# A change to a kernel

A Trainium2 kernel in Tile. Each change is traced through the code before it is run; then its result is given, and at the end why.

## The inputs

From the reference program:

~~~python
D_MODEL = 1024
BATCH = 1
SEQ = 128
DEPTH = 2
DEC_BATCH = 1
DEC_SEQ = 1024
PAST_LEN = 128
GRID_W = 64
MLA_HEADS = 8
Q_LORA = 256
KV_LORA = 128
QK_NOPE = 64
QK_ROPE = 32
V_HEAD = 64
QK_HEAD = QK_NOPE + QK_ROPE
MLA_W = MLA_HEADS * V_HEAD
CONV_W = 256
CONV_GROUPS = 4
RET_HEADS = 4
RET_DK = 64
RET_DV = 64
RET_W = RET_HEADS * RET_DV
RET_CHUNK = 128
MIX_W = MLA_W + CONV_W + RET_W
IN_COLS = Q_LORA + KV_LORA + QK_ROPE + 3 * CONV_W + 2 * RET_HEADS * RET_DK + 2 * RET_W
FFN_HIDDEN = ((8 * D_MODEL // 3 + 255) // 256) * 256
Q_BLOCK = 128
ROPE_THETA = 10000.0
EPS = 1e-6
kernel_name = "hybrid_mla_conv_retention_dit_step"
_drawn_inputs = setup_inputs
def setup_inputs(seed: int = 0) -> dict:
    key = jax.random.key(seed)
    ks = jax.random.split(key, 25)
    f32 = jnp.float32
    def nrm(k, shape, scale=1.0):
        return jax.random.normal(k, shape, f32) * scale
    def gain(k, shape):
        return 1.0 + 0.05 * jax.random.normal(k, shape, f32)
    p = 1.0 - jnp.power(2.0, -5.0 - jnp.arange(RET_HEADS, dtype=f32))
    decay_logit = jnp.log(p) - jnp.log1p(-p)
    return {
        "x_prompt": nrm(ks[0], (BATCH, SEQ, D_MODEL)),
        "x_sample": nrm(ks[1], (DEC_BATCH, DEC_SEQ, D_MODEL)),
        "cache_ckv": nrm(ks[2], (DEC_BATCH, DEPTH, PAST_LEN, KV_LORA)),
        "cache_kpe": nrm(ks[3], (DEC_BATCH, DEPTH, PAST_LEN, QK_ROPE)),
        "state_ret": nrm(ks[4], (DEC_BATCH, DEPTH, 2, RET_HEADS, RET_DK, RET_DV), 0.1),
        "c": nrm(ks[5], (DEC_BATCH, D_MODEL)),
        "c_ctx": nrm(ks[6], (D_MODEL,)),
        "ada_w": nrm(ks[7], (DEPTH, D_MODEL, 6 * D_MODEL), 0.3 * D_MODEL ** -0.5),
        "ada_b": nrm(ks[8], (DEPTH, 6 * D_MODEL), 0.01),
        "norm1_g": gain(ks[9], (DEPTH, D_MODEL)),
        "norm2_g": gain(ks[10], (DEPTH, D_MODEL)),
        "w_in": nrm(ks[11], (DEPTH, D_MODEL, IN_COLS), D_MODEL ** -0.5),
        "q_norm_g": gain(ks[12], (DEPTH, Q_LORA)),
        "kv_norm_g": gain(ks[13], (DEPTH, KV_LORA)),
        "w_q_up": nrm(ks[14], (DEPTH, Q_LORA, MLA_HEADS * QK_HEAD), Q_LORA ** -0.5),
        "w_kv_up": nrm(ks[15], (DEPTH, KV_LORA, MLA_HEADS * (QK_NOPE + V_HEAD)), KV_LORA ** -0.5),
        "q_head_norm_g": gain(ks[16], (DEPTH, QK_HEAD)),
        "k_head_norm_g": gain(ks[17], (DEPTH, QK_HEAD)),
        "conv_w": nrm(ks[18], (DEPTH, 3, CONV_W), 3 ** -0.5),
        "ret_decay_fwd": decay_logit[None, :] + nrm(ks[19], (DEPTH, RET_HEADS), 0.1),
        "ret_decay_bwd": decay_logit[None, :] + nrm(ks[20], (DEPTH, RET_HEADS), 0.1),
        "w_o": nrm(ks[21], (DEPTH, MIX_W, D_MODEL), MIX_W ** -0.5),
        "w_ffn_gate": nrm(ks[22], (DEPTH, D_MODEL, FFN_HIDDEN), D_MODEL ** -0.5),
        "w_ffn_up": nrm(ks[23], (DEPTH, D_MODEL, FFN_HIDDEN), D_MODEL ** -0.5),
        "w_ffn_down": nrm(ks[24], (DEPTH, FFN_HIDDEN, D_MODEL), FFN_HIDDEN ** -0.5),
    }
def setup_inputs(seed=0):
    import zlib
    import numpy as np
    out = dict(_drawn_inputs(seed))
    spreads = {}
    factors = {'cache_ckv': 8.0,
     'cache_kpe': 8.0,
     'state_ret': 8.0,
     'norm2_g': 4.689,
     'q_norm_g': 8.0,
     'q_head_norm_g': 8.0,
     'k_head_norm_g': 8.0}
    for name, (base, spread) in spreads.items():
        noise = np.random.default_rng([zlib.crc32(name.encode()), seed]).standard_normal(out[name].shape)
        drawn = base * np.exp(spread * noise) if base else spread * noise
        out[name] = __import__('jax').numpy.asarray(drawn.astype(out[name].dtype))
    for name, factor in factors.items():
        out[name] = (out[name] * factor).astype(out[name].dtype)
    return out
~~~

## The kernel

This version passes the check below. Parts that the changes do not touch are left out, as marked.

~~~python
from contextlib import ExitStack
import concourse.bass as bass
import concourse.tile as tile
from concourse import mybir
from concourse._compat import with_exitstack
F32 = mybir.dt.float32
F32R = mybir.dt.float32r
AF = mybir.ActivationFunctionType
ALU = mybir.AluOpType
AX = mybir.AxisListType
P = 128
L = 2
KD = 8
T = 1152
CH = 384
ORDER = (1, 2, 0)
HW = 288
HORDER = (1, 0)
NTT = 9
NH = 8
HID = 22
NP = HID // 2
DOWN = ((2, 3, 4, 5, 6), (7, 8, 9, 10, 11), (12, 13, 14, 15), (16, 17, 18, 19, 20), (21, 0, 1))
CORD = (2, 1, 0)
EPS = 1e-6
SCALE = 96.0 ** -0.5
NS, NW = 32, 12
IN_FM = ["rk0", "rk1", "rq0", "rq1", "rg0", "rg1", "q0", "q1", "kv",
         "gc0", "xi0", "gb0", "gc1", "xi1", "gb1"]
MAGIC = 0x5F3759DF
CT, CM, CB, RX = 0.7, 1.4, 0.7, 0.5
RA, RB, LEAD = 1.3, 1.0, 14
def segs(c):
    if c == 0:
        return [(0, 128, 0), (128, 384, 1)]
    return [(c * CH, (c + 1) * CH, 1)]
def span(c):
    return (c * CH, CH) if isinstance(c, int) else c
def subs(w):
    return [min(o, w - P) for o in range(0, w, P)]
COLS = [[[(0, 64, 0, 0), (128, 352, 64, 1)], [(64, 128, 0, 0), (352, 576, 64, 1)]],
        [[(576, 864, 0, 1)], [(864, 1152, 0, 1)]]]
NSP = [[(0, 352), (352, 224)], [(576, 288), (864, 288)]]
class Net:
    def __init__(self, ctx, tc, a, o):
        self.tc, self.nc, self.a, self.o = tc, tc.nc, a, o
        pool = lambda n, **k: ctx.enter_context(tc.tile_pool(name=n, **k))
        self.cp = pool("const", bufs=1)
        self.sp = pool("slots", bufs=NS)
        self.wp = pool("weights", bufs=2)
        self.tp = pool("temps", bufs=8)
        self.mp = pool("small", bufs=2)
        self.pm = pool("ps_mm", bufs=3, space=bass.MemoryType.PSUM)
        self.px = pool("ps_ax", bufs=5, space=bass.MemoryType.PSUM)
        self.n = 0
        self.after = None
        self.fin = None
        self.ready = []
    def _nm(self, s):
        self.n += 1
        return f"{s}_{self.n}"
    def S(self, name, shape=(P, T), dt=F32):
        return self.sp.tile(list(shape), dt, tag="S", name=self._nm(name))
    def Tt(self, name, shape=(P, CH), dt=F32):
        return self.tp.tile(list(shape), dt, tag="T", name=self._nm(name))
    def sm(self, name, shape, dt=F32, bufs=2):
        return self.mp.tile(list(shape), dt, tag=name, name=self._nm(name), bufs=bufs)
    def C(self, name, shape, dt=F32):
        return self.cp.tile(list(shape), dt, tag=name, name=self._nm(name))
    def mm(self, shape=(P, CH)):
        return self.pm.tile(list(shape), F32, tag="mm", name=self._nm("mm"))
    def ax(self, shape=(P, 512)):
        return self.px.tile(list(shape), F32, tag="ax", name=self._nm("ax"))
    def order(self):
        q = []
        for l in range(L):
            q += [("in", l, i) for i in range(len(IN_FM))]
            q += [("woa", l, m) for m in range(8)] + [("wob", l, j) for j in range(2)]
            q += [("wo", l, m) for m in range(8)]
            q += [("dn", l, g, m) for g in list(range(len(DOWN))) + [len(DOWN) - 1] for m in range(KD)]
        self.queue = q
        self.qpos = 0
    def wsrc(self, key):
        a = self.a
        k, l = key[0], key[1]
        if k == "in":
            return a["w_in_fm"][l, key[2]], 1024
        if k == "woa":
            return a["w_o"][l, key[2]][:, :768], 768
        if k == "wo":
            return a["w_o"][l, key[2]], 1024
        if k == "wob":
            return a["w_ob"][l, key[2]], 1024
        if k == "dn":
            n = len(DOWN[key[2]]) * P
            c = sum(map(len, DOWN[:key[2]])) * KD * P + key[3] * n
            return a["w_down"][l, :, c:c + n], n
        raise KeyError(key)
    def prep_next(self):
        if self.qpos >= len(self.queue):
            return
        key = self.queue[self.qpos]
        self.qpos += 1
        got = self.split(*self.wsrc(key))
        self.ready.append((key, got))
    def Wv(self, shape):
        n = 1
        for i in shape[1:]:
            n *= i
        names = "abc"[:len(shape) - 1]
        t = self.W()[:, :n]
        return t.rearrange(f"p ({' '.join(names)}) -> p {' '.join(names)}", **dict(zip(names[1:], shape[2:])))
    def split(self, src, n):
        raw = self.W()[:, :n]
        self.load(raw, src)
        if n <= 512:
            w = self.W(F32R)
            return self.hilo(raw, w[:, :n], w[:, 512:512 + n])
        return self.hilo(raw, self.W(F32R)[:, :n], self.W(F32R)[:, :n])
    def prep_unit(self, l, name, p, W):
        V = self.nc.vector
        t = lambda: self.Tt("r", (P, 512))
        a1, b1, a2, b2 = (t() for _ in range(4))
        for j, r in enumerate(((a1, b1), (a2, b2))):
            for i in range(2):
                self.load(r[i], self.a["w_" + name][l, 2 * p + j][:, 512 * i:512 * i + 512])
        yield
        def op(n, raw):
            w = self.W(F32R)
            W[n] = self.hilo(raw, w[:, 0:512], w[:, 512:1024])
        op("A11", a1)
        yield
        op("A12", b1)
        yield
        op("A22", b2)
        V.tensor_tensor(b2, a2, b2, op=ALU.add)
        yield
        op("S1", b2)
        V.tensor_tensor(a2, a1, a2, op=ALU.subtract)
        yield
        op("S3", a2)
        V.tensor_tensor(b2, b2, a1, op=ALU.subtract)
        yield
        op("S2", b2)
        V.tensor_tensor(b1, b1, b2, op=ALU.subtract)
        yield
        op("S4", b1)
        yield
    def load(self, dst, src):
        if self.after is None:
            return self.nc.sync.dma_start(out=dst, in_=src)
        with self.tc.issue_after(self.after):
            return self.nc.sync.dma_start(out=dst, in_=src)
    def W(self, dt=F32):
        return self.wp.tile([P, 1024], dt, tag="W", name=self._nm("W"), bufs=NW)
    def hilo(self, raw, hi, lo):
        self.nc.scalar.copy(hi, raw)
        self.nc.gpsimd.tensor_tensor(lo, raw, hi.bitcast(F32), op=ALU.subtract)
        return hi, lo
    def get(self, key, ahead=1):
        while not self.ready or (len(self.ready) <= ahead and self.qpos < len(self.queue)):
            self.prep_next()
        k, got = self.ready.pop(0)
        assert k == key, (k, key)
        return got
    def mm3(self, ps, terms, first=True, last=True):
        n = len(terms)
        for i, (wh, wl, xh, xl) in enumerate(terms):
            self.nc.tensor.matmul(ps, wh, xh, start=first and i == 0, stop=False)
            self.nc.tensor.matmul(ps, wh, xl, start=False, stop=False)
            self.nc.tensor.matmul(ps, wl, xh, start=False, stop=last and i == n - 1)
    def rsq(self, ms, shape):
        V = self.nc.vector
        y, t = self.sm("rsy", shape), self.sm("rst", shape)
        yi = y.bitcast(mybir.dt.int32)
        V.tensor_scalar(yi, ms.bitcast(mybir.dt.int32), 1, None, ALU.logical_shift_right)
        V.tensor_scalar(yi, yi, -1, MAGIC, ALU.mult, ALU.add)
        for _ in range(3):
            V.tensor_tensor(t, y, y, op=ALU.mult)
            V.scalar_tensor_tensor(t, t, -0.5, ms, ALU.mult, ALU.mult)
            V.scalar_tensor_tensor(y, t, 1.5, y, ALU.add, ALU.mult)
        return y
    def rms_sum(self, pc, sq, first, last, t0=0):
        pc = pc.rearrange("p a b -> p (a b)")
        ss = subs(sq.shape[1])
        for j, o in enumerate(ss):
            self.nc.tensor.matmul(pc, sq[:, o:o + P], self.unit[:, t0 + j, :pc.shape[1]],
                                  start=first and j == 0, stop=last and j == len(ss) - 1)
    def rms_bcast(self, pc, inv):
        return self.rms_rows(self.rms_rsq(pc, inv), pc.shape[2])
    def rms_rsq(self, pc, inv):
        n = pc.shape[1] * pc.shape[2]
        ms = self.sm("rsm", (P, n))
        self.nc.vector.tensor_scalar(ms, pc.rearrange("p a b -> p (a b)"), inv, EPS, ALU.mult, ALU.add)
        return self.rsq(ms, (P, n))
    def rms_rows(self, y, heads=1, width=CH):
        nc = self.nc
        R = self.ax()[:, :width]
# ... lines 199 to 226 left out
    def v(self, name, l):
        o, n = VEC[name]
        return self.vec[:, o + l * n:o + (l + 1) * n]
    def ada_start(self):
        nc = self.nc
        o, n = VEC["cond"]
        cond = self.vec[:, o:o + 16].rearrange("p (k i) -> p k i", i=2)
        self.sil = self.C("sil", (P, KD, 32))
        nc.gpsimd.memset(self.sil, 0.0)
        nc.scalar.activation(self.sil[:, :, 0:2], cond, AF.Silu)
        self.mod = [self.C(f"mod{l}", (P, 6, KD, 2)) for l in range(L)]
        self.ab = [self.C(f"ab{l}", (P, 2, KD, 2)) for l in range(L)]
    def ada_work(self, l, gs):
        nc = self.nc
        for g in gs:
            ps = self.ax()
            for k0 in range(0, KD, 2):
                ws = []
                for i in range(4):
                    w = self.W().rearrange("p (n m) -> p n m", n=2)
                    self.load(w, self.a["ada_w"][l, g, k0 + i // 2, :, 2 * (i % 2):2 * (i % 2) + 2, :])
                    ws.append(w)
                for _ in range(6):
                    yield
                for k in range(k0, k0 + 2):
                    for j in range(4):
                        nc.tensor.matmul(ps[32 * j:32 * j + 32, :], self.sil[:, k, :], ws[2 * (k - k0) + j // 2][:, j % 2],
                                         start=(k == 0), stop=(k == KD - 1))
                for _ in range(4):
                    yield
            self.ada_cols(l, g, ps)
            yield
# ... lines 259 to 276 left out
    def ada_half(self, e, ks):
        nc = self.nc
        ws = []
        for k in ks:
            w = self.S("aw", (P, 2, 512))
            i = self.load(w, self.a["ada_w"][0, 0, k, :, e::2, :])
            ws.append(w)
        self.after = i.ins
        return ws
    def ada_half_mm(self, ps, ws, ks=range(KD)):
        nc = self.nc
        for k in ks:
            for j in range(2):
                i = 32 * (2 * (k % 2) + j)
                nc.tensor.matmul(ps[i:i + 32, :], self.sil[:, k, :], ws[k][:, j], start=(k < 2), stop=(k >= KD - 2))
    def ada_half_cols(self, e, ps):
# ... lines 293 to 300 left out
        mod = self.mod[0]
        hs = slice(4 * e, 4 * e + 4)
        ab = self.v("ada_b", 0)[:, 0:16].rearrange("p (j h f) -> p h f j", j=2, h=2)[:, e]
        nc.vector.tensor_tensor(mod[:, 0:2, hs].rearrange("p j f i -> p f j i"), pc,
                                ab.unsqueeze(3).to_broadcast([P, 4, 2, 2]), op=ALU.add)
        nc.vector.scalar_tensor_tensor(self.ab[0][:, 0, hs], mod[:, 1, hs], 1.0,
                                       self.v("norm1", 0)[:, hs].unsqueeze(2).to_broadcast([P, 4, 2]), ALU.add, ALU.mult)
    def tick(self, n=1):
        for _ in range(n):
            next(self.side, None)
    def norm_alloc(self, n=KD):
        hi = [self.S("hh", dt=F32R) for _ in range(n)]
        lo = [self.S("hl", dt=F32R) for _ in range(n)]
        return hi, lo
    def norm_sq(self, x, c, engs=None):
        out = []
        for _ in self.norm_sq_steps(x, c, out, engs):
            pass
        return out[0]
    def norm_sq_steps(self, x, c, out, engs=None):
# ... lines 321 to 324 left out
        for k in range(KD):
# ... lines 326 to 329 left out
            else:
                (engs or (nc.vector, nc.gpsimd))[k % 2].tensor_tensor(sqs[k % 2], sqs[k % 2], t, op=ALU.add)
            if k == KD - 1:
                nc.vector.tensor_tensor(sqs[0], sqs[0], sqs[1], op=ALU.add)
                out.append(sqs[0])
            yield
    def norm_sum(self, sq):
        pc = self.ax((P, len(subs(sq.shape[1])), 1))
        self.rms_sum(pc, sq, True, True)
        return pc
    def norm_scale(self, sqs):
        return self.rms_bcast(self.norm_sum(sqs), 1.0 / 1024)
    def norm_rest(self, l, w, x, h, c, pc):
        self.norm_apply(l, w, x, h, c, self.rms_bcast(pc, 1.0 / 1024))
    def norm_apply(self, *args):
        for _ in self.norm_apply_steps(*args):
            pass
    def norm_apply_steps(self, l, w, x, h, c, y, ks=range(KD)):
        nc = self.nc
        s = slice(c * CH, (c + 1) * CH)
        for k in ks:
            t = self.Tt("xn")
            lo = h[1][k]
            for t0, t1, i in segs(c):
                A, B = self.ab[l][:, w, k, i:i + 1], self.mod[l][:, 3 * w, k, i:i + 1]
# ... lines 355 to 365 left out
    def fm(self, w, x, nk, c, ps, k0=0, k1=None):
        wh, wl = w
        s = slice(c * CH, (c + 1) * CH)
        k1 = nk if k1 is None else k1
        self.mm3(ps, [(wh[:, k * P:(k + 1) * P], wl[:, k * P:(k + 1) * P], x[0][k][:, s], x[1][k][:, s])
                      for k in range(k0, k1)], k0 == 0, k1 == nk)
    def decays(self, l):
# ... lines 373 to 376 left out
        V = nc.vector
# ... lines 378 to 469 left out
        def normed(c, y):
            cs = slice(c * CH, (c + 1) * CH)
            for p in range(2):
                r = self.rms_rows(y[:, 6 * p:6 * p + 6], 2)
                nc.vector.tensor_tensor(out[p][:, cs], out[p][:, cs], r, op=ALU.mult)
                nc.vector.tensor_tensor(out[p][:, cs], out[p][:, cs], rg[p][:, cs], op=ALU.mult)
                if c == 2:
                    mix[2 + p] = self.spill(out[p])
                yield
# ... lines 479 to 527 left out
    def in_start(self, l):
        nc, a = self.nc, self.a
        R = {}
# ... lines 531 to 558 left out
    def rk_tiles(self, l, R):
        i = len(R["rk"])
        if i < 2:
            R["rk"].append(self.S("rk"))
            R.setdefault("wrk", []).append(self.get(("in", l, i), ahead=1 - i))
    def rk_out(self, R, i, c, ps):
        self.nc.scalar.mul(R["rk"][i][:, c * CH:(c + 1) * CH], ps, 0.125)
    def tm_out(self, R, n, ps):
        nc = self.nc
        nc.scalar.copy(R["kpe"][:, n, :], ps[:, 0:32])
        for j in range(2):
            nc.vector.tensor_copy(R["rvt"][j][:, n, :], ps[:, 32 + j * P:32 + (j + 1) * P])
    def in_first(self, x, ya, R, load_x):
# ... lines 572 to 590 left out
        self.fm(R["wrk"][0], h, KD, a, pr[0], 0, 4)
        yb = self.rms_rsq(self.norm_sum(sb), 1.0 / 1024)
        self.fm(R["wrk"][1], h, KD, a, pr[1], 0, 4)
        yb = self.rms_rows(yb)
        self.norm_apply(0, 0, x, h, b, yb, half[0])
        pm = self.ax()
        self.ada_half_mm(pm, w1)
# ... lines 598 to 602 left out
        for i in range(2):
            self.fm(R["wrk"][i], h, KD, a, pr[i], 4, KD)
            self.rk_out(R, i, a, pr[i])
            if i == 0:
                self.norm_apply(0, 0, x, h, b, yb, half[1])
        for n, ps in zip(tms, pt):
            self._tm(ps, h, sl(n), R["tw"], half[1])
# ... lines 610 to 621 left out
    def in_proj(self, l, h, R, ticks):
# ... lines 623 to 627 left out
        def step(n):
            for _ in range(n):
                while bg and next(bg[0], bg) is bg:
                    bg.pop(0)
        yc = {}
        for i in range(2, len(IN_FM)):
            name = IN_FM[i]
            kind, j = name[:2], int(name[2]) if name[2:] else int(name[1]) if name[1:].isdigit() else 0
            w = self.get(("in", l, i))
            if kind in ("rq", "rg", "gc"):
                dst = self.S(name)
# ... lines 639 to 701 left out
    def spill(self, t):
        d = self.tc.dram_tile([P, T], F32, name=self._nm("spill"))
        self.nc.sync.dma_start(out=d, in_=t)
        return d
    def _tm(self, ps, h, s, tw, ks=range(KD)):
        nc = self.nc
        for k in ks:
            th, tl = tw[k // 3][0][:, k % 3], tw[k // 3][1][:, k % 3]
            nc.tensor.matmul(ps, h[0][k][:, s], th, start=(k == 0), stop=False)
            nc.tensor.matmul(ps, h[0][k][:, s], tl, start=False, stop=False)
            nc.tensor.matmul(ps, h[1][k][:, s], th, start=False, stop=(k == KD - 1))
    def conv_u(self, gc, u, ps, c):
        cs = slice(c * CH, (c + 1) * CH)
        self.nc.vector.tensor_tensor(u[:, cs], gc[:, cs], ps, op=ALU.mult)
    def conv_y(self, l, j, u, y):
        nc = self.nc
        o, _ = VEC["conv"]
        w = [self.vec[:, o + l * 6 + t * 2 + j:o + l * 6 + t * 2 + j + 1] for t in range(3)]
        nc.scalar.activation(y, u, AF.Copy, scale=w[1])
        for a, b in ((0, P), (P, T)):
            nc.vector.scalar_tensor_tensor(y[:, a + 1:b], u[:, a:b - 1], w[0], y[:, a + 1:b], ALU.mult, ALU.add)
            nc.vector.scalar_tensor_tensor(y[:, a:b - 1], u[:, a + 1:b], w[2], y[:, a:b - 1], ALU.mult, ALU.add)
    def gain_split(self, ps, g, hi, lo):
        self.nc.scalar.activation(hi, ps, AF.Copy, scale=g)
        self.nc.vector.scalar_tensor_tensor(lo, ps, g, hi.bitcast(F32), ALU.mult, ALU.subtract)
    def lat_sum(self, ps, pc, first, last, t0, more=None):
        sq = self.Tt("lsq")
        self.nc.scalar.activation(sq, ps, AF.Square)
        if more is not None:
            self.nc.vector.tensor_tensor(sq, sq, more, op=ALU.add)
        self.rms_sum(pc, sq, first, last, t0)
# ... lines 733 to 761 left out
        def fold(dst, gg):
            for i in range(2):
                for half in range(2):
                    nc.vector.tensor_tensor(
                        dst[:, i, :, half * 16:half * 16 + 16], cs[:, i],
                        gg[:, half * 16:half * 16 + 16].unsqueeze(1).to_broadcast([P, 8, 16]), op=ALU.mult)
# ... lines 768 to 784 left out
    def rope(self, x, tab, out=None):
        nc = self.nc
        out = x if out is None else out
        sh = [P, 4, x.shape[2], 32]
        t1, t2 = self.Tt("rp1", sh), self.Tt("rp2", sh)
        nc.vector.tensor_tensor(t1, x, tab[:, 0].unsqueeze(2).to_broadcast(sh), op=ALU.mult)
        nc.vector.tensor_tensor(t2, x, tab[:, 1].unsqueeze(2).to_broadcast(sh), op=ALU.mult)
        nc.vector.tensor_tensor(out[:, :, :, 0:16], t1[:, :, :, 0:16], t2[:, :, :, 16:32], op=ALU.subtract)
        nc.vector.tensor_tensor(out[:, :, :, 16:32], t2[:, :, :, 0:16], t1[:, :, :, 16:32], op=ALU.add)
    def rope_steps(self, x, tab):
        V = self.nc.vector
        sh = [P, 4, x.shape[2], 32]
        t1, t2 = self.Tt("rp1", sh), self.Tt("rp2", sh)
        V.tensor_tensor(t1, x, tab[:, 0].unsqueeze(2).to_broadcast(sh), op=ALU.mult)
        V.tensor_tensor(t2, x, tab[:, 1].unsqueeze(2).to_broadcast(sh), op=ALU.mult)
        yield
        V.tensor_tensor(x[:, :, :, 0:16], t1[:, :, :, 0:16], t2[:, :, :, 16:32], op=ALU.subtract)
        V.tensor_tensor(x[:, :, :, 16:32], t2[:, :, :, 0:16], t1[:, :, :, 16:32], op=ALU.add)
        yield
    def pair_weights(self, l, p, R):
        if ("w", p) not in R:
            raw = self.W()[:, :640]
            self.nc.sync.dma_start(out=raw, in_=self.a["w_qkv"][l, p])
            R["w", p] = self.S("qwh", (P, 640), F32R), self.S("qwl", (P, 640), F32R)
            self.hilo(raw, *R["w", p])
        return R["w", p]
    def pair_prep(self, l, p, R):
# ... lines 812 to 824 left out
        def tm(t, i):
            if i == 0:
                return pr[:, (0 if t is q else 2):(2 if t is q else 4), :]
            b = min((i - 1) // 4, 1)
            return t[b][:, i - 1 - 4 * b]
# ... lines 830 to 857 left out
        V, G = nc.vector, nc.gpsimd
# ... lines 859 to 886 left out
    def attn_tile(self, p, R):
        if ("attn", p) not in R:
            R["attn", p] = self.S("attn")
        return R["attn", p]
# ... lines 891 to 936 left out
    def gains(self, l):
        o, _ = VEC["ghead"]
        return self.vec[0:96, o + 2 * l:o + 2 * l + 1], self.vec[0:96, o + 2 * l + 1:o + 2 * l + 2]
# ... lines 940 to 1018 left out
    def finish(self):
        if self.fin is not None:
            self.fin()
        self.fin = None
# ... lines 1023 to 1041 left out
    def attention(self, l, R, x):
        mix = R["mix"]
        A = R["A"] = []
        self.pair_weights(l, 1, R)
        def heads():
            for h in range(1, NH):
                while h > 1 and ("ready", h // 2) not in R or h > self.head_lim:
                    yield 0
                yield from self.head_prep(l, h, R)
        def pairs():
            for p in range(1, 4):
                yield from self.pair_prep(l, p, R)
                if p < 3:
                    self.pair_weights(l, p + 1, R)
                yield
                yield
                R["ready", p] = True
                yield from self.prompt(l, p, R)
            while self.head_lim < 7:
                yield
            yield from self.mix_load(mix, range(6), A)
        hs, ps = heads(), pairs()
        acc = [0.0, 0.0]
        for h in range(NH):
            self.head_lim = h
            while ("T", h) not in R:
                if not next(hs):
                    next(ps)
            if h == NH - 1:
                while len(self.ready) < 2:
                    self.prep_next()
            self.head_lim = h + 1
            for kt, _ in enumerate(self.head_main(l, h, R)):
# ... lines 1075 to 1078 left out
                while acc[0] > 0:
                    w = next(hs, 0)
                    if w == 0:
                        acc[1] += acc[0] * RX
# ... lines 1083 to 1089 left out
    def mix_split(self, raw):
        out = [None, None]
        for H in HORDER:
            t = self.S("mh", (P, 2, 2 * HW), F32R)
            out[H] = t[:, 0], t[:, 1]
            for c in range(2):
                s = slice(c * HW, (c + 1) * HW)
                src = raw[:, 2 * HW * H + c * HW:2 * HW * H + (c + 1) * HW]
                self.nc.scalar.copy(t[:, 0, s], src)
                self.nc.vector.tensor_tensor(t[:, 1, s], src, t[:, 0, s].bitcast(F32), op=ALU.subtract)
        return out
    def mix_load(self, mix, js, A):
        for j in js:
            while mix[j] is None:
                yield
            raw = self.S("mr")
            self.nc.sync.dma_start(out=raw, in_=mix[j])
            A.append(self.mix_split(raw))
            yield
    def resid(self, x, m, ps, l, j, c):
        for t0, t1, i in segs(c):
            self.nc.vector.scalar_tensor_tensor(
                x[m][:, t0:t1], ps[:, t0 - c * CH:t1 - c * CH], self.mod[l][:, j, m, i:i + 1], x[m][:, t0:t1],
                ALU.mult, ALU.add)
    def w_o(self, l, R, x):
        A = R["A"]
        def group(ws, ts, H, m, c):
            ps = (self.ax if c else self.mm)((P, HW))
            s = slice(c * HW, (c + 1) * HW)
            self.mm3(ps, [(wh, wl, t[H][0][:, s], t[H][1][:, s]) for (wh, wl), t in zip(ws, ts)])
            self.resid_half(x, m, ps, l, 2, H, c)
        def rows(w, n):
            return [tuple(v[:, k * P:(k + 1) * P] for v in w) for k in range(n)]
        def first(H):
            for m in range(KD):
                w = self.get(("woa", l, m))
                for c in range(2):
                    group(rows(w, 6), A, H, m, c)
                    self.finish()
            for p in (2, 3):
                A.append(self.mix_split(R["attn", p]))
            ws = [self.get(("wob", l, j), ahead=1 - j) for j in range(2)]
            for m in range(KD):
                for c in range(2):
                    group([tuple(v[:, m * P:(m + 1) * P] for v in w) for w in ws], A[6:], H, m, c)
                if m > KD - 3:
                    self.prep_next()
                yield
        def other(H):
            for m in range(KD):
                w = self.get(("wo", l, m), ahead=1 if m < KD - 1 else 0)
                for c in range(2):
                    group(rows(w, 8), A, H, m, c)
                yield
        return lambda H: first(H) if H == HORDER[0] else other(H)
    def resid_half(self, x, m, ps, l, j, H, c):
        a = 2 * HW * H + HW * c
        cols = [(0, P, 0, 0), (P, HW, P, 1)] if a == 0 else [(a, a + HW, 0, 1)]
        for t0, t1, p0, i in cols:
            self.nc.vector.scalar_tensor_tensor(
                x[m][:, t0:t1], ps[:, p0:p0 + t1 - t0], self.mod[l][:, j, m, i:i + 1], x[m][:, t0:t1],
                ALU.mult, ALU.add)
    def boundary(self, tail, l, x, h, head):
        inv = 1.0 / 1024
        a, b, c = CORD
        sa, sb, sc = [], [], []
        qa, qb, qc = (self.norm_sq_steps(x, i, o) for i, o in ((a, sa), (b, sb), (c, sc)))
        na = iter(())
        for i, m in tail:
            if i == a:
                next(qa)
                continue
            next(qb)
            next(qc)
            if m == 0:
                y = self.rms_rsq(self.norm_sum(sa[0]), inv)
            elif m == 1:
                na = self.norm_apply_steps(l, 0, x, h, a, self.rms_rows(y))
            else:
                next(na)
        for _ in na:
            pass
        yb = self.rms_rsq(self.norm_sum(sb[0]), inv)
        head(a, 0)
        yb = self.rms_rows(yb)
        head(a, 1)
        self.norm_apply(l, 0, x, h, b, yb)
        head(a, 2)
        yc = self.rms_rsq(self.norm_sum(sc[0]), inv)
        head(a, 3)
        yc = self.rms_rows(yc)
        head(b, 0)
        head(b, 1)
        self.norm_apply(l, 0, x, h, c, yc)
        head(b, 2)
        head(b, 3)
        for i in range(4):
            head(c, i)
    def half_sq(self, x, H, out):
        g = [self.norm_sq_steps(x, s, out) for s in NSP[H]]
        for _ in zip(*g):
            yield
    def half_rsq(self, H, sqs):
        out = []
        for n, sq in enumerate(sqs):
            y = self.rms_rsq(self.norm_sum(sq), 1.0 / 1024)
            k = self.sm(f"yh{H}{n}", (P, 3), bufs=1)
            self.nc.vector.tensor_copy(k[:, :y.shape[1]], y)
            out.append(k)
        return out
    def half_apply(self, l, x, H, ys, h):
        nc = self.nc
        R = [self.rms_rows(y, 1, w) for y, (_, w) in zip(ys, NSP[H])]
        ab, mod = self.ab[l][:, 1], self.mod[l][:, 3]
        for kp in range(4):
            b = self.S("hb", (P, 4, HW))
            for e in range(2):
                k = kp + 4 * e
                for c in range(2):
                    for t0, t1, p0, i in COLS[H][c]:
                        n = 0 if t1 <= NSP[H][1][0] else 1
                        o = t0 - NSP[H][n][0]
                        nc.vector.scalar_tensor_tensor(b[:, (1 - c, 2 + c)[e], p0:p0 + t1 - t0], x[k][:, t0:t1],
                                                       ab[:, k, i:i + 1], R[n][:, o:o + t1 - t0], ALU.mult, ALU.mult)
                v = b[:, 2 * e:2 * e + 2]
                for lo, hi, i in ((0, 64, 0), (64, HW, 1)) if H == 0 else ((0, HW, 1),):
                    nc.scalar.activation(v[:, :, lo:hi], v[:, :, lo:hi], AF.Identity, bias=mod[:, k, i:i + 1])
            t = self.S("ht", (P, 4, HW))
            B12, B11, B21, B22 = (b[:, i] for i in range(4))
            V = nc.vector
            V.tensor_tensor(t[:, 0], B12, B11, op=ALU.subtract)
            V.tensor_tensor(t[:, 1], B22, t[:, 0], op=ALU.subtract)
            V.tensor_tensor(t[:, 2], B22, B12, op=ALU.subtract)
            V.tensor_tensor(t[:, 3], B21, t[:, 1], op=ALU.subtract)
            th, tl = self.hilo(t, self.S("hth", (P, 4, HW), F32R), self.S("htl", (P, 4, HW), F32R))
            if kp % 2 == 0:
                X, Y, Z = (self.S(n, (P, 4, HW), F32R) for n in ("hx", "hy", "hz"))
                bh, bl = [(X, 0), (X, 1), (X, 2)], [(Y, 0), (Y, 1), (Y, 2)]
                cuts = [(1, 4, X[:, 0:3], Y[:, 0:3])]
            else:
                bh, bl = [(X, 3), (Z, 0), (Z, 1)], [(Y, 3), (Z, 2), (Z, 3)]
                cuts = [(1, 2, X[:, 3:4], Y[:, 3:4]), (2, 4, Z[:, 0:2], Z[:, 2:4])]
            for i0, i1, hi, lo in cuts:
                nc.scalar.copy(hi, b[:, i0:i1])
                V.tensor_tensor(lo, b[:, i0:i1], hi.bitcast(F32), op=ALU.subtract)
            ops = {f"T{i + 1}": (th[:, i], tl[:, i]) for i in range(4)}
            for n, (xh, ih), (xl, il) in zip(("B11", "B21", "B22"), bh, bl):
                ops[n] = (xh[:, ih], xl[:, il])
            h.append(ops)
            yield
    def gate_up(self, W, h, first=False):
        nc, V = self.nc, self.nc.vector
        out = self.S("gu", (P, 4, HW))
        c11, c12, c21, c22 = (out[:, i] for i in range(4))
        u = [self.Tt("u", (P, 2, HW)) for _ in range(2)]
        m1, u2, t5, t7 = (u[i // 2][:, i % 2] for i in range(4))
        add = lambda o, x, ps: V.tensor_tensor(o, x, ps, op=ALU.add)
        def p1(ps):
            nc.scalar.copy(m1, ps)
        def p7(ps):
            add(t7, u2, ps)
            add(c22, t5, ps)
        todo = [("A11", "B11", p1), ("A12", "B21", lambda ps: add(c11, m1, ps)), ("S2", "T2", lambda ps: add(u2, m1, ps)),
                ("S1", "T1", lambda ps: add(t5, u2, ps)), ("S3", "T3", p7), ("S4", "B22", lambda ps: add(c12, t5, ps)),
                ("A22", "T4", lambda ps: add(c21, t7, ps))]
        n = 4 if first else 1
        for i0 in [0] + list(range(n, 7)):
            some = todo[i0:i0 + (n if i0 == 0 else 1)]
            ps = [(self.mm if (i0 + i) % 2 else self.ax)((P, HW)) for i in range(len(some))]
            for k in range(4):
                d = slice(k * P, (k + 1) * P)
                for p, (a, b, _) in zip(ps, some):
                    self.mm3(p, [(W[a][0][:, d], W[a][1][:, d], *h[k][b])], k == 0, k == 3)
            for p, (_, _, done) in zip(ps, some):
                done(p)
            for _ in some:
                yield None
        yield out
    def hidden(self, l, hs, units, prep, beside, gd):
        nc = self.nc
        prods = [(u, n) for u in range(len(units)) for n in ("gate", "up")]
        g = {}
        for i, (u, n) in enumerate(prods):
            p, halves = units[u]
            W, nxt = prep[i][0], prep[i + 1][1] if i + 1 < len(prods) else iter(())
            side = beside.get(u, iter(()))
            t = 0
            for _ in prep[i][1]:
                pass
            next(nxt, None)
            for H in halves:
                for o in self.gate_up(W, hs[H], i == 0):
                    if o is not None:
                        break
                    t += 1
                    if len(halves) == 1 or t not in (1, 3, 6, 8, 10, 12, 14):
                        next(nxt, None)
                    if t % 3 == 0 or u:
                        next(side, None)
                if n == "gate":
                    nc.scalar.activation(o, o, AF.Silu)
                    g[H] = o
                    continue
                v = g.pop(H)
                for jj in range(2):
                    s = slice(2 * jj, 2 * jj + 2)
                    nc.vector.tensor_tensor(v[:, s], v[:, s], o[:, s], op=ALU.mult)
                if p not in gd:
                    gd[p] = self.tc.dram_tile([P, 2, T], F32, name=self._nm("gd"))
                if H == 0:
                    w = v.rearrange("p (j c) n -> p j c n", j=2)
                    for t0, n0, p0 in ((0, 64, 0), (128, 224, 64)):
                        for jj in range(2):
                            d = gd[p][:, jj, t0:t0 + 2 * n0].rearrange("p (c n) -> p c n", c=2)
                            nc.sync.dma_start(out=d, in_=w[:, jj, :, p0:p0 + n0])
                else:
                    nc.sync.dma_start(out=gd[p][:, :, 576:1152], in_=v.rearrange("p (j c) n -> p j (c n)", j=2))
            if n == "up":
                for _ in side:
                    pass
            if i == len(prods) - 2:
                self.prep_next()
    def g_load(self, gd, tiles, out, chunks):
        nc = self.nc
        for t in tiles:
            raw = self.S("gr")
            nc.sync.dma_start(out=raw, in_=gd[t // 2][:, t % 2, :])
            hi, lo = self.S("gh", dt=F32R), self.S("gl", dt=F32R)
            out.append((hi, lo))
            for s in [slice(c * CH, (c + 1) * CH) for c in chunks] or [slice(0, T)]:
                nc.scalar.copy(hi[:, s], raw[:, s])
                nc.vector.tensor_tensor(lo[:, s], raw[:, s], hi[:, s].bitcast(F32), op=ALU.subtract)
            yield
    def down(self, l, x, xd, gd, first, out):
        g = first
        for gi in range(len(DOWN) - 1):
            nxt = []
            ld = self.g_load(gd, DOWN[gi + 1], nxt, ())
            for m in range(KD):
                w = self.get(("dn", l, gi, m))
                if gi == 0:
                    for k in range(m + 1 if m else 0, min(m + 2, KD)):
                        self.nc.sync.dma_start(out=x[k], in_=xd[:, k, :])
                for c in range(3):
                    self.down_mm(l, x, w, g, m, c)
                    if gi or m > 3:
                        self.tick(2)
                if gi or m > 1:
                    next(ld, None)
            for _ in ld:
                pass
            g = nxt
        def tail():
            for cs in (CORD[:1], CORD[1:]):
                for m in range(KD):
                    w = self.get(("dn", l, len(DOWN) - 1, m), ahead=1 if cs[0] == CORD[0] or m < KD - 2 else 0)
                    for c in cs:
                        self.down_mm(l, x, w, g, m, c)
                        if out is not None:
                            s = slice(c * CH, (c + 1) * CH)
                            self.nc.sync.dma_start(out=out[:, m, s], in_=x[m][:, s])
                    yield cs[0], m
        return tail()
    def down_mm(self, l, x, w, g, m, c):
        ps = self.mm()
        s = slice(c * CH, (c + 1) * CH)
        self.mm3(ps, [(w[0][:, j * P:(j + 1) * P], w[1][:, j * P:(j + 1) * P], hi[:, s], lo[:, s])
                      for j, (hi, lo) in enumerate(g)])
        self.resid(x, m, ps, l, 5, c)
    def mixer(self, l, x, o_tail):
        a, b = HORDER
        sa, sb = [], []
        for _ in zip(o_tail(a), self.half_sq(x, a, sa)):
            pass
        hs = {a: [], b: []}
        qb = self.half_sq(x, b, sb)
        units = [(0, (a,))] + [(p, (a, b)) for p in range(1, NP)] + [(0, (b,))]
        prep = []
        for p, _ in units:
            for n in ("gate", "up"):
                W = {}
                prep.append((W, self.prep_unit(l, n, p, W)))
        ga = None
        for m, _ in enumerate(o_tail(b)):
            next(prep[0][1], None)
            if m == 0:
                ya = self.half_rsq(a, sa)
                ga = self.half_apply(l, x, a, ya, hs[a])
            else:
                next(ga, None)
            next(qb)
        for _ in qb:
            pass
        yb = self.half_rsq(b, sb)
        xd = self.tc.dram_tile([P, KD, T], F32, name=self._nm("xmid"))
        for k in range(KD):
            self.nc.sync.dma_start(out=xd[:, k, :], in_=x[k])
        gd = {}
        first = []
        ld = self.g_load(gd, DOWN[0], first, CORD)
        self.hidden(l, hs, units, prep, {0: self.half_apply(l, x, b, yb, hs[b]), len(units) - 1: ld}, gd)
        x = [self.S("x") for _ in range(KD)]
        if l + 1 < L:
            self.side = self.ada_work(l + 1, range(3))
        return x, self.down(l, x, xd, gd, first, self.o["yT"] if l == L - 1 else None)
    def run(self):
        nc, a = self.nc, self.a
        self.order()
        self.consts()
        self.ada_start()
        x = [self.S("x") for _ in range(KD)]
        def load_x(c):
            s = slice(c * CH, (c + 1) * CH)
            for k in range(KD):
                self.load(x[k][:, s], a["xT"][:, k, s])
        load_x(ORDER[0])
        self.side = iter(())
        y = self.norm_scale(self.norm_sq(x, ORDER[0]))
        ya = self.S("ya", (P, CH))
        nc.scalar.copy(ya, y)
        w0 = self.ada_half(0, range(4))
        self.R = self.in_start(0)
        w0 += self.ada_half(0, range(4, KD))
        pm = self.ax()
        self.ada_half_mm(pm, w0)
        self.ada_half_cols(0, pm)
        tail = None
        spill = a["xT"]
        for l in range(L):
            if l == 0:
                self.side = self.ada_work(0, (1, 2))
            else:
                for _ in self.side:
                    pass
            R = self.R
            R["rk"] = []
            if l == 0:
                h = self.in_first(x, ya, R, load_x)
            else:
                h = self.norm_alloc()
                self.boundary(tail, l, x, h, lambda c, i: self.in_chunk(l, h, R, c, i))
                spill = self.tc.dram_tile([P, KD, T], F32, name="xspill")
                for k in range(KD):
                    nc.sync.dma_start(out=spill[:, k, :], in_=x[k])
            self.after = None
            self.in_proj(l, h, R, 2 if l == 0 else 0)
            for _ in self.side:
                pass
            self.attention(l, R, x)
            x = [self.S("x") for _ in range(KD)]
            for k in range(KD):
                nc.sync.dma_start(out=x[k], in_=spill[:, k, :])
            x, tail = self.mixer(l, x, self.w_o(l, R, x))
            if l + 1 < L:
                self.R = self.in_start(l + 1)
        for _ in tail:
            pass
_W = [("norm1", 8, L), ("norm2", 8, L), ("q_norm", 2, L), ("kv_norm", 1, L), ("ghead", 2, L), ("grope", 64, L),
      ("conv", 6, L), ("decay", 8, L), ("ada_b", 48, L), ("cond", 16, 1), ("sel", 8, 1), ("sel2", 4, 1), ("kidx", 2, 1), ("eye8", 8, 1)]
VEC, _o = {}, 0
for _n, _c, _k in _W:
    VEC[_n] = (_o, _c)
    _o += _c * _k
NVEC = _o
@with_exitstack
def trunk(ctx: ExitStack, tc: tile.TileContext, a, o):
    Net(ctx, tc, a, o).run()
def host_arrays(i):
    import numpy as np
    g = {k: np.asarray(v) for k, v in i.items()}
    out = {}
    def cont(x):
        return np.ascontiguousarray(x)
    def ktiles(w):
        return w.reshape(w.shape[0] // P, P, w.shape[1]).transpose(1, 0, 2)
    xs = np.concatenate([g["x_prompt"][0], g["x_sample"][0]], axis=0)
    out["xT"] = cont(xs.T.reshape(KD, P, T).transpose(1, 0, 2))
    perm = np.concatenate([np.arange(0, 8), np.arange(16, 24), np.arange(8, 16), np.arange(24, 32)])
    off = {"q0": 0, "q1": 128, "kv": 256, "gb0": 416, "gb1": 544, "gc0": 672, "gc1": 800, "xi0": 928, "xi1": 1056,
           "rq0": 1184, "rq1": 1312, "rk0": 1440, "rk1": 1568, "rg0": 1952, "rg1": 2080}
    w = g["w_in"]
    out["w_in_fm"] = cont(np.stack([np.stack([ktiles(w[l][:, off[n]:off[n] + P]).reshape(P, KD * P) for n in IN_FM])
                                    for l in range(L)]))
    tmc = np.concatenate([384 + perm, np.arange(1696, 1952)])
    out["w_in_tm"] = cont(np.stack([ktiles(w[l][:, tmc]) for l in range(L)]))
    hperm = np.concatenate([np.arange(64), 64 + perm])
    qkv = []
    for l in range(L):
        row = []
        for p in range(4):
            cq = np.concatenate([(2 * p + j) * 96 + hperm for j in range(2)])
            ck = np.concatenate([(2 * p + j) * 128 + np.arange(64) for j in range(2)]
                                + [(2 * p + j) * 128 + 64 + np.arange(64) for j in range(2)])
            row.append(np.concatenate([ktiles(g["w_q_up"][l][:, cq]).reshape(P, 384), g["w_kv_up"][l][:, ck]], axis=1))
        qkv.append(np.stack(row))
    out["w_qkv"] = cont(np.stack(qkv))
    rows = np.concatenate([np.arange(512, 768), np.arange(768, 1024), np.arange(0, 512)])
    out["w_o"] = cont(np.stack([np.stack([ktiles(g["w_o"][l][rows][:, m * P:(m + 1) * P]).reshape(P, 8 * P)
                                          for m in range(KD)]) for l in range(L)]))
    out["w_ob"] = cont(g["w_o"][:, 256:512, :].reshape(L, 2, P, 1024))
    for n in ("gate", "up"):
        w = g["w_ffn_" + n]
        out["w_" + n] = cont(np.stack([np.stack([ktiles(w[l][:, t * P:(t + 1) * P]).reshape(P, KD * P)
                                                 for t in range(HID)]) for l in range(L)]))
    wd = g["w_ffn_down"].reshape(L, HID, P, KD, P)
    out["w_down"] = cont(np.concatenate([wd[:, list(t)].transpose(0, 2, 3, 1, 4).reshape(L, P, -1) for t in DOWN], axis=2))
    out["ada_w"] = cont(g["ada_w"].reshape(L, KD, P, 3, 4, 512).transpose(0, 3, 1, 2, 4, 5))
    out["ckv_ctx"] = cont(g["cache_ckv"][0].transpose(0, 2, 1))
    out["kpe_ctx"] = cont(g["cache_kpe"][0][:, :, perm])
    out["state_ret"] = cont(g["state_ret"][0].transpose(0, 1, 3, 2, 4))
    f32 = np.float32
    cols = []
    def cl(x, n):
        cols.append(x.reshape(L * n, P).T)
    cl(g["norm1_g"], 8)
    cl(g["norm2_g"], 8)
    cl(g["q_norm_g"], 2)
    cl(g["kv_norm_g"], 1)
    gh = np.ones((P, L, 2), f32)
    gh[0:64, :, 0] = g["q_head_norm_g"][:, 0:64].T
    gh[0:64, :, 1] = g["k_head_norm_g"][:, 0:64].T
    cols.append(gh.reshape(P, L * 2))
    gr = np.stack([g["q_head_norm_g"][:, 64 + perm], g["k_head_norm_g"][:, 64 + perm]], axis=1)
    cols.append(np.broadcast_to(gr.reshape(1, L * 64), (P, L * 64)))
    cols.append(g["conv_w"].reshape(L, 3, 2, P).transpose(3, 0, 1, 2).reshape(P, L * 6))
    dec = np.stack([g["ret_decay_fwd"], g["ret_decay_bwd"]], axis=1)
    cols.append(np.broadcast_to(dec.reshape(1, L * 8), (P, L * 8)))
    cols.append(g["ada_b"].reshape(L * 48, P).T)
    cols.append(np.stack([g["c_ctx"], g["c"][0]]).reshape(2, KD, P).transpose(2, 1, 0).reshape(P, 16))
    sel = np.zeros((P, 8), f32)
    for j in range(8):
        sel[32 * (j // 2) + j % 2, j] = 1.0
    cols.append(sel)
    cols.append(sel[:, 0:4] + sel[:, 4:8])
    idx = np.arange(P, dtype=f32)
    cols.append(np.stack([127 - idx, idx], axis=1))
    eye = np.zeros((P, 8), f32)
    eye[:8] = np.eye(8, dtype=f32)
    cols.append(eye)
    out["vecs"] = cont(np.concatenate(cols, axis=1))
    out["ident"] = np.eye(P, dtype=f32)
    kk, qq = idx[:, None], idx[None, :]
    out["ret_tab"] = cont(np.stack([np.abs(qq - kk), (qq >= kk).astype(f32), (kk >= qq).astype(f32),
                                    np.broadcast_to(qq + 1, (P, P)), np.broadcast_to(128 - qq, (P, P))],
                                   axis=1).astype(f32))
    pos = np.arange(1024)
    freqs = np.power(f32(10000.0), -np.arange(0, 16, 2, dtype=f32) / f32(16))
    ang = np.concatenate([(pos // 64).astype(f32)[:, None] * freqs, (pos % 64).astype(f32)[:, None] * freqs], axis=1)
    ang = ang.reshape(8, P, 16).transpose(1, 0, 2)
    out["rope"] = cont(np.stack([np.cos(ang), np.sin(ang)], axis=1).astype(f32))
    return out
_OUTS = {"yT": (P, KD, T), "ckv": (L, P, P), "kpe": (L, P, 32), "state": (L, P, 4, 64)}
def kernel(**inputs):
    import numpy as _np
    import concourse.bacc as _bacc
    import concourse.tile as _tile
    from concourse.bass_utils import run_bass_kernel_spmd as _run
    nc = _bacc.Bacc("TRN2", target_bir_lowering=False, num_devices=1, dynamic_dma_scratch_size=1024)
    host = host_arrays(inputs)
    arrays, a, o = {}, {}, {}
    for name, v in host.items():
        arrays[f"in_{name}"] = v
        a[name] = nc.dram_tensor(f"in_{name}", v.shape, F32, kind="ExternalInput").ap()
    for name, shape in _OUTS.items():
        o[name] = nc.dram_tensor(f"out_{name}", shape, F32, kind="ExternalOutput").ap()
    with _tile.TileContext(nc) as tc:
        trunk(tc, a, o)
    r = _run(nc, [arrays], core_ids=[0]).results[0]
    y = _np.asarray(r["out_yT"]).transpose(2, 1, 0).reshape(T, 1024)
    inv = _np.concatenate([_np.arange(0, 8), _np.arange(16, 24), _np.arange(8, 16), _np.arange(24, 32)])
    ckv = _np.asarray(r["out_ckv"]).transpose(0, 2, 1)[None]
# ... lines 1561 to 1565 left out
~~~

## The check

Each version is built for the chip and then run in the instruction-level simulator with its race detector on. The run must end, and the outputs must be finite and agree with the reference within bounds. A version can fail by a data race, a semaphore race, a deadlock, NaN or inf, wrong values, a read of memory that it has not written, or a refusal by the build. The simulator fills memory that was never written with NaN and refuses most reads of bytes that still belong to an earlier tile. Tile gives a tile its slot at its first write; tiles of one tag take their slots in the order in which the code first writes them, while other ready work may be reordered; a deadlock over slots is found when the kernel is built.

## Change 1, to the kernel above

~~~diff
--- before.py
+++ after.py
@@ -1284,7 +1284,7 @@
                     t += 1
                     if len(halves) == 1 or t not in (1, 3, 6, 8, 10, 12, 14):
                         next(nxt, None)
-                    if t % 3 == 0 or u:
+                    if t == 3 or u > 1:
                         next(side, None)
                 if n == "gate":
                     nc.scalar.activation(o, o, AF.Silu)
@@ -1304,7 +1304,7 @@
                             nc.sync.dma_start(out=d, in_=w[:, jj, :, p0:p0 + n0])
                 else:
                     nc.sync.dma_start(out=gd[p][:, :, 576:1152], in_=v.rearrange("p (j c) n -> p j (c n)", j=2))
-            if n == "up":
+            if n == "up" and beside.get(u + 1) is not side:
                 for _ in side:
                     pass
             if i == len(prods) - 2:
@@ -1363,7 +1363,7 @@
             pass
         hs = {a: [], b: []}
         qb = self.half_sq(x, b, sb)
-        units = [(0, (a,))] + [(p, (a, b)) for p in range(1, NP)] + [(0, (b,))]
+        units = [(0, (a,)), (1, (a,))] + [(p, (a, b)) for p in range(2, NP)] + [(0, (b,)), (1, (b,))]
         prep = []
         for p, _ in units:
             for n in ("gate", "up"):
@@ -1385,9 +1385,10 @@
         for k in range(KD):
             self.nc.sync.dma_start(out=xd[:, k, :], in_=x[k])
         gd = {}
+        late = self.half_apply(l, x, b, yb, hs[b])
         first = []
         ld = self.g_load(gd, DOWN[0], first, CORD)
-        self.hidden(l, hs, units, prep, {0: self.half_apply(l, x, b, yb, hs[b]), len(units) - 1: ld}, gd)
+        self.hidden(l, hs, units, prep, {0: late, 1: late, len(units) - 1: ld}, gd)
         x = [self.S("x") for _ in range(KD)]
         if l + 1 < L:
             self.side = self.ada_work(l + 1, range(3))
~~~

### Trace

1. The diff, hunk by hunk.
 - `hidden`, stepping: `t % 3 == 0 or u` becomes `t == 3 or u > 1`. It paces the side generator, which uses tags S and ax.
 - `hidden`, draining: the drain is skipped when the next unit has the same side object.
 - `mixer`, `units`: pair 1 is split into an `(a,)` unit and a final `(b,)` unit. This touches `gd[1]` (DRAM), the W tiles and gu slots.
 - `mixer`, `late`: one `half_apply` generator is shared by units 0 and 1. `ld` stays on `len(units) - 1`.

2. Unit list. `HORDER = (1, 0)` gives a = 1, b = 0. The units are (0,(1)), (1,(1)), pairs 2 to 10 with both halves, (0,(0)), (1,(0)). That makes 13 units and 26 products. `prep` is built from the same list, so `prep[i]` matches product i. Every pair gets both halves once.

3. Is `hs[b]` complete before unit 2 reads it? `gate_up` with one half yields None seven times: 4+3 when first, otherwise seven singles. `t == 3` is met once per product. Unit 0 gate gives kp 0, unit 0 up kp 1, unit 1 gate kp 2, unit 1 up kp 3. After unit 0 up, `beside.get(1) is not side` is false, so there is no drain. After unit 1 up, `beside.get(2)` is None, so the drain runs and ends the generator. Four entries stand in `hs[b]`; unit 2 is its first reader. Closed by those counts.

4. Could the S slots (32) run out, since x lives longer? `hs[a]` holds 14: th and tl four times, plus X, Y, Z twice. At kp 0: 14 + 8 x + 6 (b, t, th, tl, X, Y) + 1 gu = 29. At kp 1: 14 + 6 x + 4 kept + 2 gu + 5 new = 31. At kp 2, before x[2] and x[6] go: 14 + 4 + 7 + 1 gu + 4 = 30. At kp 3: 14 + 2 + 11 + 2 gu + b, t = 31; then x[3] and x[7] fall free once b is built, before th and tl are written. An old v awaiting its store leaves by a DMA that needs no slot. No cycle arises in these sums.

5. W slots (12). A product has seven operands. For a single half, the first `next(nxt)` only loads; trips 1 to 7 make A11, A12, A22, S1, S3, S2, S4 of the next product, while trip t finishes one current operand. About seven or eight are live. For product 0, four operands are consumed before the first extra one. Units 1 and 12 follow this pattern.

6. PSUM. The `R` rows of `late` may stay in ax across units 0 and 1; the ending of `rms_rows` is left out. Even with two held, three of five ax buffers remain. The first batch takes two ax and two mm, and single products take one bank in turn. No held bank waits on a later allocation in the printed code.

7. Who writes `gd[1]` before its first read? Unit 1 (H = 1) creates `gd[1]` and stores only `gd[p][:, :, 576:1152]`. Columns 0:576 are stored by the `H == 0` branch, using columns 0:64 and 64:128 of the first slice, and 128:352 and 352:576 of the second. For pair 1 that branch now runs only in unit 12, product 25 (up), after its `gate_up` finishes.

8. When does `ld` read? `{..., len(units) - 1: ld}` attaches it to unit 12. In product 24 (gate) u = 12, so `u > 1` steps it at t = 1. `g_load` takes t from `DOWN[0] = (2, 3, 4, 5, 6)`. Its first line is `dma_start(out=raw, in_=gd[2 // 2][:, 0, :])`, all 1152 columns of `gd[1]`. At t = 2, tile 3 reads `gd[1][:, 1, :]`. Tiles 4, 5 and 6 read `gd[2]` and `gd[3]`, complete from units 2 and 3. All five loads are traced during product 24.

9. Could the tracking put the store first? The read precedes the store in the code, so the recorded dependency makes the later store wait for the read (WAR). Nothing carries the store backwards, and its value needs product 25. Before the change the last unit was pair 0, whose tiles 0 and 1 stand in `DOWN[4]` and load much later. Now 576 columns of each of tiles 2 and 3 are read while never written, in layer 0 already.

10. Consequence. If that read is let through, `raw[:, 0:576]` carries the fill for unwritten DRAM, NaN, into `hi` and `lo`. `down` with gi = 0 would multiply it into x for those columns, and later into yT. The Trainium skill does not say how a simulator reports such a DRAM read; the check names both the unwritten read and the NaN.

11. Weighing. Side pacing, slots, W tiles and PSUM hold on the printed lines. One fault is certain on every schedule: `g_load` reads `gd[1]` columns 0:576 before any write to them. The read comes first and the NaN follows from it, so the forecast is a read of unwritten memory, with NaN as the nearest alternative.

Verdict before the run: it reads memory that it has not written, or goes out of bounds (chance of passing: 3 in 100).

### Result

The version produced NaN or inf.

~~~text
NonfiniteError: gd_1489_8043 has 73728 nan elements, 50%
~~~

## Trying a fix

Steps 7 to 9 found it. The 73728 nan elements of `gd_1489_8043` are 128 x 576, half of one 128 x 1152 row: columns 0:576 of pair 1. The `units` line defers their store past `ld`. The repair must defer a pair outside `DOWN[0]`; pair `NP - 1` lies in `DOWN[3]` and `DOWN[4]`.

~~~diff
--- before.py
+++ after.py
@@ -1364,5 +1364,5 @@
         hs = {a: [], b: []}
         qb = self.half_sq(x, b, sb)
-        units = [(0, (a,)), (1, (a,))] + [(p, (a, b)) for p in range(2, NP)] + [(0, (b,)), (1, (b,))]
+        units = [(0, (a,)), (NP - 1, (a,))] + [(p, (a, b)) for p in range(1, NP - 1)] + [(0, (b,)), (NP - 1, (b,))]
         prep = []
         for p, _ in units:
~~~

Pairs 1, 2 and 3 are now full in units 2 to 4, before `ld` reads tiles 2 to 6 in unit 12. Tiles 20 and 21 load only inside `down`, after both stores of pair 10, and each pair still gets each half once. There remain 13 units of the same shapes, so S, W and PSUM demand keeps the pattern that already built. A race or wrong value that the NaN hid is the remaining risk, and a small one. Chance of passing: 91 in 100.

The patched version passed the check.

The pass confirms that no load meets the unwritten half any more and that the counts of the split still hold; the patched version was not run on a chip. The patch cures the fault. It keeps both one-half openings and the shared `late`; pair 1 is whole again and pair 10 is split in its place. Moving tiles 2 and 3 out of `DOWN[0]` would be another place to mend.

## Why change 1 failed

The rule comes from the code: a tile in `DOWN[0]` must belong to a pair whose both halves are stored before the last unit, because `ld` is stepped from the first trip of that unit. A store that stands later in the code gets no dependency that puts it ahead of the load. Before the change pair 1 was a full unit, which protected the same loads. By the code a chip would also be harmed: it would use whatever bytes that DRAM held (not run).

The trace in hindsight. The fault was found, but the forecast of the first report was not right: step 11 expected "a read of unwritten memory", while the checker reported NaN in the `gd` slice. Steps 7 to 9 decided it.

Step 4 is false at kp 2: "14 + 4 + 7 + 1 gu + 4 = 30". An even kp also writes X and Y (Z is first written at the next kp), so six tiles are new: 32 if x[2] and x[6] are counted with all six, 30 without them. The two x tiles fall free once b is built, before the other five are written, so the sum does not block.

Step 6 rests on the left-out end of `rms_rows`. The patched version keeps the number and shape of the units and the side pacing, and it passes, so those doubts close.

To carry over. When a work unit is split so that part of a DRAM tile is stored later, list every load of that tile with its columns and check that each is traced after the last store of those columns, above all loads prefetched beside the final unit.
